# Two-layer encoder: gated convolution, windowed attention, squared-ReLU MLPs, RMS norms

A Trainium2 kernel in raw Bass, and a series of changes to it. Each change is traced through the code, then its result is given.

The kernel keeps the 512-token activations transposed in `xs` and streams 1024 by 128 weight units from DRAM through four `raw` slots. Each unit and each input to its products is split into a high and a low part, by the Scalar engine (`w_h`, `a_h`, `h_h`) and the Vector engine (`w_l`, `a_l`, `h_l`), and the Tensor engine adds three products per k-tile into the PSUM banks in `dense`. Unit 0 is split in four two-k-tile pieces so that the first products can start early: `piece_hi` and `piece_split` count the first three pieces, `w_hi` and `w_split` the last. Every engine runs its own program, with runtime loops over chunks and head pairs, and counting semaphores such as `raw_in`, `w_split`, `unit_done` and `taken` order accesses across engines. The SP queue refills a `raw` slot only after `w_split` shows that the slot's previous unit has been split.

## The inputs

The reference program's inputs, by name, type and shape:

~~~text
x: float32 [1, 512, 1024]
norm_mix: float32 [2, 1024]
conv_w_in: float32 [1, 1024, 3072]
conv_w: float32 [1, 3, 1024]
conv_w_out: float32 [1, 1024, 1024]
attn_w_qkv: float32 [1, 1024, 3072]
attn_rpb: float32 [1, 16, 15, 31]
attn_w_o: float32 [1, 1024, 1024]
norm_mlp: float32 [2, 1024]
mlp_w_up: float32 [2, 1024, 4096]
mlp_w_down: float32 [2, 4096, 1024]
norm_final: float32 [1024]
~~~

## The kernel

This version passes the check below.

~~~python
import concourse.bass as bass
from concourse import mybir
from contextlib import ExitStack
P = 128
D = 1024
SEQ = 512
KT = D // P
HEADS = 16
HD = D // HEADS
ROWS, GW, WIN = 8, 64, 16
CHUNKS = 4
EPS = 1e-6
U_CV = 0
U_B = U_CV + 2 * KT
U_OUT = U_B + KT
U_MLP0 = U_OUT + KT
U_ATT = U_MLP0 + CHUNKS * 2 * KT
U_WO = U_ATT + 3 * KT
U_MLP1 = U_WO + KT
U_END = U_MLP1 + CHUNKS * 2 * KT
AHEAD = 2
KEYS = [(0, 23), (8, 31), (24, 31), (40, 24)]
HALVES = [(0, 1), (2, 3)]
CHUNKS_OF = [[(ROWS * c0, P), (ROWS * c0 + P, ROWS * nk - P)] for c0, nk in KEYS]
PROB_W = max(2 * ROWS * (KEYS[a][1] + KEYS[b][1]) for a, b in HALVES)
BIAS_W = ROWS * (23 + 31 + 24)
MASKED = -1e30
def encoder(nc, x, weights, small, rpb, out):
    f32, f32r = mybir.dt.float32, mybir.dt.float32r
    ALU, ACT = mybir.AluOpType, mybir.ActivationFunctionType
    ctx = ExitStack()
    with ctx:
        def sb(name, shape, dt=f32):
            return ctx.enter_context(nc.sbuf_tensor(name, shape, dt))
        def sem(name):
            return ctx.enter_context(nc.semaphore(name))
        xs = sb("xs", [P, KT, SEQ])
        a_h = sb("a_h", [P, KT, SEQ], f32r)
        a_l = sb("a_l", [P, KT, SEQ], f32r)
        h_h = sb("h_h", [P, KT, SEQ], f32r)
        h_l = sb("h_l", [P, KT, SEQ], f32r)
        raw = [sb(f"raw{s}", [P, KT, P]) for s in range(4)]
        w_h = [sb(f"w_h{s}", [P, KT, P], f32r) for s in range(4)]
        w_l = [sb(f"w_l{s}", [P, KT, P], f32r) for s in range(4)]
        par = sb("par", [P, 8 * KT])
        bias = sb("bias", [P, HEADS, BIAS_W])
        BIAS_AT = [0, 8 * 23, 8 * 23, 8 * 54]
        ones = sb("ones", [P, P])
        ident = sb("ident", [P, P])
        squares = sb("squares", [P, 3 * SEQ])
        ssq = squares[:, 0:SEQ]
        sq = [squares[:, SEQ * (s + 1):SEQ * (s + 2)] for s in range(2)]
        head_bias = [squares[:, BIAS_W * s:BIAS_W * (s + 1)] for s in range(2)]
        rstd = sb("rstd", [P, SEQ])
        ev = [sb(f"ev{s}", [P, SEQ]) for s in range(2)]
        ev2 = [sb(f"ev2{s}", [P, SEQ]) for s in range(2)]
        diag = ev2[1]
        qT, kT, vT = ev[0], ev[1], ev2[0]
        shared = sb("shared", [P, 2 * PROB_W + 3 * 1024])
        zc = shared[:, 0:4096].rearrange("p (m t) -> p m t", m=KT)
        zp = shared[:, 4096:4096 + 528]
        prob = [shared[:, PROB_W * n:PROB_W * (n + 1)] for n in range(2)]
        probT = [shared[:, 2 * PROB_W + 1024 * n:2 * PROB_W + 1024 * (n + 1)] for n in range(2)]
        v_sb = shared[:, 2 * PROB_W + 2048:2 * PROB_W + 3072].rearrange("p (c f) -> p c f", c=8)
        tok = sb("tok", [P, 5, 4])
        stat = sb("stat", [P, 2, 4, 4])
        bank = [ctx.enter_context(nc.psum_tensor(f"bank{b}", [P, 512], f32)) for b in range(8)]
        dense = bank[0:4]
        score, tposed = bank[2:4], bank[4:6]
        vtr = bank[6:8]
        misc = bank[6]
        sums, spread = bank[7][:, 0:4], bank[6]
        def score_at(half, n):
            first, width = (0 if n == 0 else ROWS * KEYS[HALVES[half][0]][1]), ROWS * KEYS[HALVES[half][n]][1]
            return slice(first, first + width)
        def prob_at(half, par_, n):
            at = score_at(half, n)
            offset = par_ * PROB_W // 2
            return slice(offset + at.start, offset + at.stop)
        scratch = nc.dram_tensor("bias_rows", [HEADS, ROWS, 31, ROWS], f32, kind="Internal").ap()
        raw_in = [sem(f"raw_in{s}") for s in range(4)]
        w_hi = sem("w_hi")
        w_split = sem("w_split")
        unit_done = sem("unit_done")
        taken = sem("taken")
        x_in = [sem(f"x_in{m}") for m in range(KT)]
        par_in = sem("par_in")
        rows_in = sem("rows_in")
        bias_in = sem("bias_in")
        sq_done = sem("sq_done")
        ssq_added = sem("ssq_added")
        ssq_zero = sem("ssq_zero")
        a_hi = sem("a_hi")
        a_ready = sem("a_ready")
        ssq_done = sem("ssq_done")
        diag_ready = sem("diag_ready")
        spread_done = sem("spread_done")
        rstd_ready = sem("rstd_ready")
        piece_hi = sem("piece_hi")
        piece_split = sem("piece_split")
        var_ready = sem("var_ready")
        std_ready = sem("std_ready")
        y_ready = sem("y_ready")
        square_ready = sem("square_ready")
        inv_ready = sem("inv_ready")
        pt_ready_o = sem("pt_ready_o")
        banks_zero = sem("banks_zero")
        h_hi = sem("h_hi")
        h_ready = sem("h_ready")
        const_ready = sem("const_ready")
        pad_zero = sem("pad_zero")
        masks = sem("masks")
        bias_ready = sem("bias_ready")
        v_ready = sem("v_ready")
        vtr_done = sem("vtr_done")
        s_done, s_free, neg_ready = (sem(n) for n in ("s_done", "s_free", "neg_ready"))
        exp_done, p_ready, t_done, pt_ready, pv_done = (
            sem(n) for n in ("exp_done", "p_ready", "t_done", "pt_ready", "pv_done"))
        out_ready = sem("out_ready")
        stored = sem("stored")
        chain = sem("chain")
        def gain(n, m):
            return par[:, n * KT + m:n * KT + m + 1]
        def tap(n, m):
            return par[:, (5 + n) * KT + m:(5 + n) * KT + m + 1]
        def landed(v, i=0, per=4):
            if per == 3:
                n = v - U_ATT
                return n % 3, 16 * (U_ATT // 4 + n // 3 + i + 1)
            if v < U_WO:
                return v % 4, 16 * (v // 4 + i + 1)
            n = v - U_WO
            before = U_ATT // 4 + (KT if n % 4 < 3 else 0)
            return n % 4, 16 * (before + n // 4 + i + 1)
        X_FINAL = [None, U_OUT, U_ATT - KT, U_WO, U_END - KT]
        block = ctx.enter_context(nc.Block())
        def adds_before(n):
            return KT * n - min(n, 1)
        @block.sync
        def _(sp):
            def load(u, v, i=0, per=4):
                slot, _ = landed(v, i, per)
                if v >= 3:
                    sp.wait_ge(w_split, u - 2)
                sp.dma_start(raw[slot][:], weights[bass.ds(u, 1), :, :].rearrange("u p n -> (u p) n")
                             .rearrange("p (k n) -> p k n", k=KT)).then_inc(raw_in[slot], 16)
            sp.dma_start(par[:], small).then_inc(par_in, 16)
            sp.dma_start(xs[:, 0, :], x[0]).then_inc(x_in[0], 16)
            load(0, 0)
            for m in range(1, KT):
                sp.dma_start(xs[:, m, :], x[m]).then_inc(x_in[m], 16)
            load(1, 1)
            load(2, 2)
            load(3, 3)
            for r in range(ROWS):
                sp.dma_start(scratch[:, r, :, :], rpb[:, :, 7 - r:15 - r]).then_inc(rows_in, 16)
            for g in range(4):
                with sp.Fori(4 * g + 1, 4 * g + 5) as i:
                    for s in range(4):
                        load(4 * i + s, 4 + s, i - 1)
                sp.wait_ge(rows_in, 16 * ROWS)
                sp.wait_ge(masks, 1)
                for c in range(4 * g, 4 * g + 4):
                    for blk in (0, 1, 3):
                        col = WIN * blk + c
                        start = min(max(col - WIN // 2, 0), GW - WIN)
                        at, first = start - KEYS[blk][0], start - col + WIN - 1
                        dst = bias[8 * c:8 * c + 8, :, BIAS_AT[blk] + 8 * at:BIAS_AT[blk] + 8 * at + 128]
                        src = scratch[:, :, first:first + WIN, :].rearrange("h r c k -> r h (c k)")
                        sp.dma_start(dst, src).then_inc(bias_in, 16)
            with sp.Fori(17, U_ATT // 4) as i:
                for s in range(4):
                    load(4 * i + s, 4 + s, i - 1)
            with sp.Fori(0, KT) as i:
                for s in range(3):
                    load(3 * i + (U_ATT + s), U_ATT + s, i, 3)
            with sp.Fori(0, (U_END - U_WO) // 4) as i:
                for s in range(4):
                    load(4 * i + (U_WO + s), U_WO + s, i)
            for m in range(KT):
                sp.wait_ge(out_ready, m + 1)
                sp.dma_start(out[m], zc[:, m, :]).then_inc(stored, 16)
            sp.wait_ge(stored, 16 * KT)
        @block.gpsimd
        def _(pool):
            pool.memset(ones[:], 1.0).then_inc(const_ready, 1)
            pool.memset(ident[:], 0.0).then_inc(const_ready, 1)
            pool.wait_ge(const_ready, 2)
            pool.affine_select(out=ident[:], in_=ident[:], compare_op=ALU.not_equal, fill=1.0, base=0,
                               pattern=[[-1, P]], channel_multiplier=1).then_inc(const_ready, 1)
            for m in range(KT):
                pool.wait_ge(x_in[m], 16)
                pool.tensor_tensor(zc[:, m, :], xs[:, m, :], xs[:, m, :], ALU.mult).then_inc(sq_done, 1)
            pool.memset(zp, 0.0).then_inc(pad_zero, 1)
            pool.memset(bias[:], MASKED).then_inc(masks, 1)
            def sum_squares(n):
                pool.wait_ge(ssq_done, n)
                if n == 3:
                    pool.wait_ge(s_free, HEADS)
                pool.memset(ssq, 0.0).then_inc(ssq_zero, 1)
                pool.wait_ge(ssq_zero, n)
                for m in range(KT if n < 4 else KT - 1):
                    pool.wait_ge(sq_done, KT * n + m + 1)
                    if m:
                        pool.wait_ge(ssq_added, adds_before(n) + m)
                    pool.tensor_tensor(ssq, ssq, sq[m % 2], ALU.add).then_inc(ssq_added, 1)
            def copy_bias(par_, head):
                pool.tensor_copy(head_bias[par_], bias[:, bass.ds(head, 1), :].rearrange("p a k -> p (a k)")
                                 ).then_inc(bias_ready, 1)
            for n in range(1, 5):
                sum_squares(n)
                if n == 2:
                    pool.wait_ge(ssq_done, 3)
                    pool.wait_ge(bias_in, 16 * 3 * WIN)
                    copy_bias(0, 0)
                    copy_bias(1, 1)
                    with pool.Fori(1, KT) as j:
                        for par_ in range(2):
                            pool.wait_ge(s_free, 2 * j)
                            copy_bias(par_, 2 * j + par_)
        def mlp_start(n):
            return U_MLP0 if n == 0 else U_MLP1
        def h_before(n):
            return KT if n == 0 else KT * (1 + CHUNKS + 1)
        @block.tensor
        def _(pe):
            def product(u, slot, bank, hi, lo, ready=None, free=3, ks=range(KT), pieces=False):
                if not pieces:
                    pe.wait_ge(w_split, u + 1)
                if free is not None:
                    pe.wait_ge(taken, u - free)
                for k in ks:
                    if pieces and k % 2 == 0:
                        if k < KT - 2:
                            pe.wait_ge(piece_split, k // 2 + 1)
                        else:
                            pe.wait_ge(w_split, 1)
                    if ready is not None:
                        pe.wait_ge(ready[0], ready[1] + (k + 1))
                    nc.tensor.matmul(dense[bank][:], w_h[slot][:, k, :], hi[:, k, :], start=k == 0, stop=False)
                    nc.tensor.matmul(dense[bank][:], w_h[slot][:, k, :], lo[:, k, :], start=False, stop=False)
                    last = nc.tensor.matmul(dense[bank][:], w_l[slot][:, k, :], hi[:, k, :], start=False,
                                            stop=k == KT - 1)
                if KT - 1 in ks:
                    last.then_inc(unit_done, 1)
            def sum_over_features(n):
                pe.wait_ge(ssq_added, adds_before(n + 1))
                for t in range(4):
                    last = nc.tensor.matmul(sums[:, t:t + 1], ssq[:, P * t:P * t + P], ones[:, 0:1],
                                            start=True, stop=True)
                last.then_inc(ssq_done, 1)
            def spread_rstd(n):
                pe.wait_ge(diag_ready, n + 1)
                nc.tensor.matmul(spread[:], ones[:], diag[:], start=True, stop=True).then_inc(spread_done, 1)
            def products(first, count, hi, lo, ready=None, norm=None, start=0):
                if norm is not None:
                    product(first, 0, 0, hi, lo, ready)
                    sum_over_features(norm)
                    product(first + 1, 1, 1, hi, lo)
                    spread_rstd(norm)
                    product(first + 2, 2, 2, hi, lo)
                    product(first + 3, 3, 3, hi, lo)
                    start = 1
                with pe.Fori(start, count // 4) as i:
                    for s in range(4):
                        product(first + 4 * i + s, s, s, hi, lo, ready if s == 0 else None)
            pe.wait_ge(const_ready, 3)
            for _ in range(11):
                nc.tensor.matmul(bank[5][:, 0:P], ones[:], ident[:], start=True, stop=True)
            product(0, 0, 0, a_h, a_l, (a_ready, 0), None, pieces=True)
            product(1, 1, 1, a_h, a_l, None, None)
            sum_over_features(0)
            product(2, 2, 2, a_h, a_l, None, None)
            spread_rstd(0)
            product(3, 3, 3, a_h, a_l, None, None)
            products(U_CV, 2 * KT, a_h, a_l, start=1)
            products(U_B, KT, a_h, a_l)
            products(U_OUT, KT, h_h, h_l, (h_ready, 0))
            def mlp(n, norm):
                def chunk(c, first=None):
                    u = mlp_start(n) + 2 * KT * c
                    products(u, KT, a_h, a_l, (a_ready, KT * norm) if first is not None else None, first)
                    products(u + KT, KT, h_h, h_l, (h_ready, h_before(n) + KT * c))
                chunk(0, norm)
                with pe.Fori(1, CHUNKS) as c:
                    chunk(c)
            mlp(0, 1)
            def scores(half, pair):
                if half == 0:
                    pe.wait_ge(taken, 3 * pair + (U_ATT + 3))
                pe.wait_ge(s_free, 2 * pair + half)
                for n, b in enumerate(HALVES[half]):
                    c0, nk = KEYS[b]
                    for par_ in range(2):
                        rows = slice(HD * par_, HD * par_ + HD)
                        last = nc.tensor.matmul(score[par_][:, score_at(half, n)], qT[rows, P * b:P * b + P],
                                                kT[rows, ROWS * c0:ROWS * (c0 + nk)], start=True, stop=True)
                last.then_inc(s_done, 1)
            def transposes(half, pair):
                pe.wait_ge(p_ready, 2 * pair + (half + 1))
                pe.wait_ge(pt_ready, 2 * pair + half)
                pe.wait_ge(pt_ready_o, 2 * pair + half)
                for par_ in range(2):
                    for n, b in enumerate(HALVES[half]):
                        at = prob_at(half, par_, n).start
                        for c, (_, width) in enumerate(CHUNKS_OF[b]):
                            t = 2 * n + c
                            last = nc.tensor.transpose(tposed[par_][0:width, P * t:P * t + P],
                                                       prob[half][:, at + P * c:at + P * c + width], ident[:])
                last.then_inc(t_done, 1)
            def values(half, pair):
                pe.wait_ge(pt_ready, 2 * pair + (half + 1))
                pe.wait_ge(pt_ready_o, 2 * pair + (half + 1))
                if half == 0:
                    pe.wait_ge(v_ready, pair + 1)
                for n, b in enumerate(HALVES[half]):
                    for c in range(2):
                        for par_ in range(2):
                            rows = slice(HD * par_, HD * par_ + HD)
                            at = 512 * par_ + P * (2 * n + c)
                            last = nc.tensor.matmul(misc[rows, P * b:P * b + P], v_sb[:, 2 * b + c, rows],
                                                    probT[half][:, at:at + P], start=c == 0, stop=c == 1)
                last.then_inc(pv_done, 1)
            def value_transposes(pair):
                pe.wait_ge(taken, 3 * pair + (U_ATT + 1))
                pe.wait_ge(h_ready, pair + KT * (1 + CHUNKS))
                for c in range(2):
                    for b in range(4):
                        at, width = CHUNKS_OF[b][c]
                        last = nc.tensor.transpose(vtr[c][0:width, P * b:P * b + P], vT[:, at:at + width], ident[:])
                last.then_inc(vtr_done, 1)
            attn_tiles = (h_ready, KT * (1 + CHUNKS))
            def pair_step(pair, u):
                product(u, 0, 0, a_h, a_l, None, 0)
                value_transposes(pair)
                scores(0, pair)
                product(u + 1, 1, 1, a_h, a_l, None, 2)
                scores(1, pair)
                transposes(0, pair)
                product(u + 2, 2, 0, a_h, a_l, None, 1)
                transposes(1, pair)
                values(0, pair)
                values(1, pair)
            def last_pair(pair):
                def part(s, ks):
                    product(U_WO + s, s, s, h_h, h_l, attn_tiles, None, ks)
                pe.wait_ge(taken, U_WO)
                part(0, range(3))
                value_transposes(pair)
                scores(0, pair)
                part(0, range(3, KT - 1))
                scores(1, pair)
                part(1, range(2))
                transposes(0, pair)
                part(1, range(2, KT - 1))
                pe.wait_ge(s_free, 2 * pair + 2)
                part(2, range(2))
                transposes(1, pair)
                values(0, pair)
                part(2, range(2, 4))
                values(1, pair)
                part(2, range(4, KT - 1))
            product(U_ATT, 0, 0, a_h, a_l, (a_ready, 2 * KT))
            sum_over_features(2)
            product(U_ATT + 1, 1, 1, a_h, a_l)
            spread_rstd(2)
            product(U_ATT + 2, 2, 2, a_h, a_l)
            pe.wait_ge(banks_zero, 3)
            with pe.Fori(0, KT - 1) as j:
                pair_step(j, 3 * j + (U_ATT + 3))
            last_pair(KT - 1)
            for s in range(3):
                product(U_WO + s, s, s, h_h, h_l, attn_tiles, None, [KT - 1])
            product(U_WO + 3, 3, 3, h_h, h_l)
            products(U_WO, KT, h_h, h_l, start=1)
            mlp(1, 3)
            sum_over_features(4)
            spread_rstd(4)
        @block.scalar
        def _(act):
            def split_hi(v, vc=None, i=0, per=4, idle=False):
                vc = v if vc is None else vc
                slot, count = landed(vc, i, per)
                act.wait_ge(raw_in[slot], count)
                if vc >= 3 and not idle:
                    act.wait_ge(unit_done, v - 2)
                nc.scalar.activation(w_h[slot][:], raw[slot][:], ACT.Copy).then_inc(w_hi, 1)
            def square(n, m):
                if m < 2:
                    act.wait_ge(ssq_done, n)
                else:
                    act.wait_ge(ssq_added, adds_before(n) + m - 1)
                nc.scalar.activation(sq[m % 2], xs[:, m, :], ACT.Square).then_inc(sq_done, 1)
            def split_x(n, m):
                if n:
                    act.wait_ge(taken, X_FINAL[n] + m + 1)
                else:
                    act.wait_ge(x_in[m], 16)
                if n == 4:
                    square(n, m)
                dst = a_h if n < 4 else zc
                nc.scalar.activation(dst[:, m, :], xs[:, m, :], ACT.Copy, scale=gain(n, m)).then_inc(a_hi, 1)
                if 0 < n < 4:
                    square(n, m)
            def root(n):
                act.wait_ge(var_ready, n + 1)
                nc.scalar.activation(tok[:, 1, :], tok[:, 0, :], ACT.Sqrt).then_inc(std_ready, 1)
            def second_hi(m, ready, count, func):
                act.wait_ge(ready, count)
                nc.scalar.activation(h_h[:, m, :], ev[m % 2][:], func).then_inc(h_hi, 1)
            act.wait_ge(const_ready, 1)
            nc.scalar.activation(tok[:, 4, :], ones[:, 0:4], ACT.Copy)
            act.wait_ge(par_in, 16)
            for k in range(KT):
                split_x(0, k)
                if k % 2 == 0:
                    if k == 0:
                        act.wait_ge(raw_in[0], 16)
                    nc.scalar.activation(w_h[0][:, k:k + 2, :], raw[0][:, k:k + 2, :], ACT.Copy
                                         ).then_inc(piece_hi if k < KT - 2 else w_hi, 1)
            split_hi(1)
            split_hi(2)
            root(0)
            for u in range(U_CV + 1, U_B):
                split_hi(u + AHEAD)
            for m in range(KT):
                split_hi(U_B + m + AHEAD, U_B + m + AHEAD)
                second_hi(m, y_ready, m + 1, ACT.Copy)
            for m in range(KT):
                split_hi(U_OUT + m + AHEAD, U_OUT + m + AHEAD)
                split_x(1, m)
            def mlp(n, norm):
                def chunk(c, first=False, last=False):
                    u = mlp_start(n) + 2 * KT * c
                    i = 4 * c
                    for m in range(KT):
                        vc = mlp_start(n) + m + AHEAD
                        split_hi(u + (m + AHEAD), vc, i)
                        if first and m == 0:
                            root(norm)
                        second_hi(m, taken, u + (m + 1), ACT.Square)
                    for m in range(KT):
                        vc = mlp_start(n) + KT + m + AHEAD
                        if not (last and n == 1 and m >= KT - AHEAD):
                            split_hi(u + (KT + m + AHEAD), vc, i)
                        if last:
                            split_x(norm + 1, m)
                chunk(0, first=True)
                with act.Fori(1, CHUNKS - 1) as c:
                    chunk(c)
                chunk(CHUNKS - 1, last=True)
            mlp(0, 1)
            def pair_step(pair, u):
                hi = lambda s: split_hi(u + (s + AHEAD), U_ATT + 3 + s + AHEAD, pair, 3)
                if u is not None:
                    hi(0)
                else:
                    split_hi(U_WO + AHEAD)
                act.wait_ge(vtr_done, pair + 1)
                for c in range(2):
                    last = nc.scalar.activation(v_sb.rearrange("p (b c) f -> p b c f", c=2)[:, :, c, :],
                                                vtr[c][:].rearrange("p (b f) -> p b f", b=4), ACT.Copy)
                last.then_inc(v_ready, 1)
                def exps(half):
                    act.wait_ge(neg_ready, 2 * pair + (half + 1))
                    for par_ in range(2):
                        for n in range(2):
                            t = prob[half][:, prob_at(half, par_, n)]
                            q = 2 * par_ + n
                            last = nc.scalar.activation(t, t, ACT.Exp, bias=stat[:, half, 1, q:q + 1],
                                                        accum_out=stat[:, half, 2, q:q + 1])
                    last.then_inc(exp_done, 1)
                def evacuate(half):
                    act.wait_ge(t_done, 2 * pair + (half + 1))
                    nc.scalar.activation(probT[half][:, 0:512], tposed[0][:], ACT.Copy).then_inc(pt_ready, 1)
                if u is not None:
                    hi(1)
                else:
                    split_hi(U_WO + 3, idle=True)
                exps(0)
                if u is not None:
                    hi(2)
                exps(1)
                evacuate(0)
                evacuate(1)
                act.wait_ge(pv_done, 2 * pair + 2)
                nc.scalar.activation(h_h[:, bass.ds(pair, 1), :].rearrange("p a t -> p (a t)"), misc[:],
                                     ACT.Copy).then_inc(h_hi, 1)
            for s in range(3):
                split_hi(U_ATT + s + AHEAD, None, 0, 3)
                if s == 0:
                    root(2)
            with act.Fori(0, KT - 1) as j:
                pair_step(j, 3 * j + (U_ATT + 3))
            pair_step(KT - 1, None)
            for m in range(KT):
                if m > 1:
                    split_hi(U_WO + m + AHEAD)
                split_x(3, m)
            mlp(1, 3)
            root(4)
        @block.vector
        def _(dve):
            steps = [0]
            def link(instruction):
                steps[0] = steps[0] + 1
                instruction.then_inc(chain, 1)
                dve.wait_ge(chain, steps[0])
            def split_lo(v, vc, i=0, per=4):
                slot, _ = landed(vc, i, per)
                dve.wait_ge(w_hi, v + 1)
                nc.vector.tensor_tensor(w_l[slot][:], raw[slot][:], w_h[slot][:].bitcast(f32),
                                        ALU.subtract).then_inc(w_split, 1)
            def split_x(n, m):
                dve.wait_ge(a_hi, KT * n + m + 1)
                nc.vector.scalar_tensor_tensor(out=a_l[:, m, :], in0=xs[:, m, :], scalar=gain(n, m),
                                               in1=a_h[:, m, :].bitcast(f32), op0=ALU.mult,
                                               op1=ALU.subtract).then_inc(a_ready, 1)
            def inverse_rms(n):
                dve.wait_ge(ssq_done, n + 1)
                nc.vector.tensor_scalar(tok[:, 0, :], sums, 1.0 / D, EPS, ALU.mult, ALU.add).then_inc(var_ready, 1)
                dve.wait_ge(std_ready, n + 1)
                link(nc.vector.reciprocal(tok[:, 2, :], tok[:, 1, :]))
                link(nc.vector.tensor_tensor(tok[:, 3, :], tok[:, 2, :], tok[:, 2, :], ALU.mult))
                link(nc.vector.scalar_tensor_tensor(out=tok[:, 3, :], in0=tok[:, 3, :], scalar=-0.5,
                                                    in1=tok[:, 0, :], op0=ALU.mult, op1=ALU.mult))
                link(nc.vector.scalar_tensor_tensor(out=tok[:, 3, :], in0=tok[:, 3, :], scalar=1.5,
                                                    in1=tok[:, 2, :], op0=ALU.add, op1=ALU.mult))
                for t in range(4):
                    last = nc.vector.tensor_scalar(diag[:, P * t:P * t + P], ident[:], tok[:, 3, t:t + 1], None,
                                                   ALU.mult)
                last.then_inc(diag_ready, 1)
                if n == 0:
                    split_lo(3, 3)
                    split_lo(4, 4)
                dve.wait_ge(spread_done, n + 1)
                if n < 4:
                    nc.vector.tensor_copy(rstd[:], spread[:]).then_inc(rstd_ready, 1)
                    dve.wait_ge(rstd_ready, n + 1)
            def scaled(u, bank, dst):
                dve.wait_ge(unit_done, u + 1)
                nc.vector.tensor_tensor(dst, dense[bank][:], rstd[:], ALU.mult).then_inc(taken, 1)
            def residual(u, bank, m):
                dve.wait_ge(unit_done, u + 1)
                nc.vector.tensor_tensor(xs[:, m, :], dense[bank][:], xs[:, m, :], ALU.add).then_inc(taken, 1)
            dve.wait_ge(par_in, 16)
            for k in range(KT):
                split_x(0, k)
                if k % 2 == 0:
                    if k < KT - 2:
                        dve.wait_ge(piece_hi, k // 2 + 1)
                    else:
                        dve.wait_ge(w_hi, 1)
                    nc.vector.tensor_tensor(w_l[0][:, k:k + 2, :], raw[0][:, k:k + 2, :],
                                            w_h[0][:, k:k + 2, :].bitcast(f32), ALU.subtract
                                            ).then_inc(piece_split if k < KT - 2 else w_split, 1)
            split_lo(1, 1)
            for m in range(2, KT):
                dve.wait_ge(sq_done, m + 1)
                if m >= 4:
                    dve.wait_ge(ssq_added, m - 3)
                nc.vector.tensor_tensor(zc[:, m % 2, :], zc[:, m % 2, :], zc[:, m, :],
                                        ALU.add).then_inc(ssq_added, 1)
            dve.wait_ge(ssq_added, KT - 2)
            nc.vector.tensor_tensor(ssq, zc[:, 0, :], zc[:, 1, :], ALU.add).then_inc(ssq_added, 1)
            split_lo(2, 2)
            inverse_rms(0)
            dve.wait_ge(pad_zero, 1)
            for m in range(KT):
                u = U_CV + 2 * m
                if m > 1:
                    split_lo(u + 2, u + 2)
                scaled(u, u % 4, ev[0][:])
                if m:
                    split_lo(u + 3, u + 3)
                scaled(u + 1, (u + 1) % 4, ev[1][:])
                dve.wait_ge(taken, u + 2)
                link(nc.vector.tensor_tensor(zp[:, 8:520], ev[0][:], ev[1][:], ALU.mult))
                nc.vector.tensor_copy(zp[:, 1:8], zp[:, 512:519])
                link(nc.vector.tensor_copy(zp[:, 520:527], zp[:, 9:16]))
                link(nc.vector.tensor_scalar(ev2[0][:], zp[:, 0:512], tap(0, m), None, ALU.mult))
                link(nc.vector.scalar_tensor_tensor(out=ev2[1][:], in0=zp[:, 8:520], scalar=tap(1, m),
                                                    in1=ev2[0][:], op0=ALU.mult, op1=ALU.add))
                link(nc.vector.scalar_tensor_tensor(out=zc[:, m, :], in0=zp[:, 16:528], scalar=tap(2, m),
                                                    in1=ev2[1][:], op0=ALU.mult, op1=ALU.add))
            for m in range(KT):
                u = U_B + m
                split_lo(u + 2, u + 2)
                scaled(u, m % 4, ev2[m % 2][:])
                dve.wait_ge(taken, u + 1)
                nc.vector.tensor_tensor(ev[m % 2][:], ev2[m % 2][:], zc[:, m, :], ALU.mult).then_inc(y_ready, 1)
                dve.wait_ge(y_ready, m + 1)
                dve.wait_ge(h_hi, m + 1)
                nc.vector.tensor_tensor(h_l[:, m, :], ev[m % 2][:], h_h[:, m, :].bitcast(f32),
                                        ALU.subtract).then_inc(h_ready, 1)
            for m in range(KT):
                u = U_OUT + m
                split_lo(u + 2, u + 2)
                residual(u, m % 4, m)
                split_x(1, m)
            def mlp(n, norm):
                def chunk(c, first=False, last=False):
                    u = mlp_start(n) + 2 * KT * c
                    i = 4 * c
                    for m in range(KT):
                        split_lo(u + (m + AHEAD), mlp_start(n) + m + AHEAD, i)
                        if first and m == 0:
                            inverse_rms(norm)
                        tile = h_before(n) + KT * c + (m + 1)
                        dve.wait_ge(unit_done, u + (m + 1))
                        nc.vector.scalar_tensor_tensor(out=ev[m % 2][:], in0=dense[m % 4][:], scalar=0.0,
                                                       in1=rstd[:], op0=ALU.max, op1=ALU.mult).then_inc(taken, 1)
                        dve.wait_ge(taken, u + (m + 1))
                        nc.vector.tensor_tensor(ev2[m % 2][:], ev[m % 2][:], ev[m % 2][:],
                                                ALU.mult).then_inc(square_ready, 1)
                        dve.wait_ge(square_ready, tile - (KT if n == 0 else 2 * KT))
                        dve.wait_ge(h_hi, tile)
                        nc.vector.tensor_tensor(h_l[:, m, :], ev2[m % 2][:], h_h[:, m, :].bitcast(f32),
                                                ALU.subtract).then_inc(h_ready, 1)
                    for m in range(KT):
                        if not (last and n == 1 and m >= KT - AHEAD):
                            split_lo(u + (KT + m + AHEAD), mlp_start(n) + KT + m + AHEAD, i)
                        residual(u + (KT + m), m % 4, m)
                        if last and norm < 3:
                            split_x(norm + 1, m)
                chunk(0, first=True)
                with dve.Fori(1, CHUNKS - 1) as c:
                    chunk(c)
                chunk(CHUNKS - 1, last=True)
            for b in tposed:
                nc.vector.memset(b[:], 0.0).then_inc(banks_zero, 1)
            mlp(0, 1)
            def soft_scores(half, pair):
                done = 2 * pair + (half + 1)
                dve.wait_ge(s_done, done)
                dve.wait_ge(bias_ready, 2 * pair + 2)
                nc.vector.memset(stat[:, half, 2, :], 0.0)
                for par_ in range(2):
                    for n, b in enumerate(HALVES[half]):
                        q = 2 * par_ + n
                        last = nc.vector.tensor_tensor_reduce(
                            out=prob[half][:, prob_at(half, par_, n)], in0=score[par_][:, score_at(half, n)],
                            in1=head_bias[par_][:, BIAS_AT[b]:BIAS_AT[b] + ROWS * KEYS[b][1]],
                            scale=1.0, scalar=-3e38, op0=ALU.add, op1=ALU.max,
                            accum_out=stat[:, half, 0, q:q + 1])
                last.then_inc(s_free, 1)
                dve.wait_ge(s_free, done)
                nc.vector.tensor_scalar(stat[:, half, 1, :], stat[:, half, 0, :], -1.0, None,
                                        ALU.mult).then_inc(neg_ready, 1)
            def normalise(half, pair):
                done = 2 * pair + (half + 1)
                dve.wait_ge(exp_done, done)
                nc.vector.reciprocal(stat[:, half, 3, :], stat[:, half, 2, :]).then_inc(inv_ready, 1)
                dve.wait_ge(inv_ready, done)
                for par_ in range(2):
                    for n in range(2):
                        t = prob[half][:, prob_at(half, par_, n)]
                        q = 2 * par_ + n
                        last = nc.vector.tensor_scalar(t, t, stat[:, half, 3, q:q + 1], None, ALU.mult)
                last.then_inc(p_ready, 1)
            def evacuate(half, pair):
                dve.wait_ge(t_done, 2 * pair + (half + 1))
                nc.vector.tensor_copy(probT[half][:, 512:1024], tposed[1][:]).then_inc(pt_ready_o, 1)
            def take_v(u):
                scaled(u, 0, vT[:])
            def take_q(u):
                dve.wait_ge(unit_done, u + 1)
                nc.vector.scalar_tensor_tensor(out=qT[:], in0=dense[1][:], scalar=HD ** -0.5, in1=rstd[:],
                                               op0=ALU.mult, op1=ALU.mult).then_inc(taken, 1)
            def take_k(u, bank_=0):
                scaled(u, bank_, kT[:])
            def pair_step(pair, u):
                lo = lambda s: split_lo(u + (s + AHEAD), U_ATT + 3 + s + AHEAD, pair, 3)
                if u is not None:
                    lo(0)
                    dve.wait_ge(vtr_done, pair + 1)
                    take_v(u)
                else:
                    split_lo(U_WO + AHEAD, U_WO + AHEAD)
                soft_scores(0, pair)
                if u is not None:
                    lo(1)
                else:
                    split_lo(U_WO + 3, U_WO + 3)
                normalise(0, pair)
                soft_scores(1, pair)
                if u is not None:
                    take_q(u + 1)
                    lo(2)
                normalise(1, pair)
                evacuate(0, pair)
                if u is not None:
                    take_k(u + 2)
                evacuate(1, pair)
                dve.wait_ge(h_hi, pair + (KT * (1 + CHUNKS) + 1))
                high = h_h[:, bass.ds(pair, 1), :].rearrange("p a t -> p (a t)").bitcast(f32)
                low = h_l[:, bass.ds(pair, 1), :].rearrange("p a t -> p (a t)")
                nc.vector.tensor_tensor(low, misc[:], high, ALU.subtract).then_inc(h_ready, 1)
            split_lo(U_ATT + 2, U_ATT + 2, 0, 3)
            inverse_rms(2)
            take_v(U_ATT)
            split_lo(U_ATT + 3, U_ATT + 3, 0, 3)
            take_q(U_ATT + 1)
            nc.vector.memset(vtr[1][:], 0.0).then_inc(banks_zero, 1)
            take_k(U_ATT + 2, 2)
            split_lo(U_ATT + 4, U_ATT + 4, 0, 3)
            with dve.Fori(0, KT - 1) as j:
                pair_step(j, 3 * j + (U_ATT + 3))
            pair_step(KT - 1, None)
            for m in range(KT):
                if m > 1:
                    split_lo(U_WO + m + AHEAD, U_WO + m + AHEAD)
                residual(U_WO + m, m % 4, m)
                split_x(3, m)
            mlp(1, 3)
            dve.wait_ge(sq_done, 5 * KT)
            dve.wait_ge(ssq_added, adds_before(5) - 1)
            nc.vector.tensor_tensor(ssq, ssq, sq[(KT - 1) % 2], ALU.add).then_inc(ssq_added, 1)
            inverse_rms(4)
            for m in range(KT):
                dve.wait_ge(a_hi, 4 * KT + m + 1)
                nc.vector.tensor_tensor(zc[:, m, :], zc[:, m, :], spread[:], ALU.mult).then_inc(out_ready, 1)
def kernel(x, norm_mix, conv_w_in, conv_w, conv_w_out, attn_w_qkv, attn_rpb, attn_w_o, norm_mlp,
           mlp_w_up, mlp_w_down, norm_final):
    import numpy as np
    import concourse.bacc as bacc
    from concourse.bass_utils import run_bass_kernel_spmd
    def units(w, rows, cols):
        block = w[P * KT * rows:P * KT * (rows + 1), P * cols:P * (cols + 1)]
        return block.reshape(KT, P, P).transpose(1, 0, 2).reshape(P, KT * P)
    w_in, w_qkv = conv_w_in[0], attn_w_qkv[0]
    order = []
    for m in range(KT):
        order += [units(w_in, 0, KT + m), units(w_in, 0, 2 * KT + m)]
    order += [units(w_in, 0, m) for m in range(KT)]
    order += [units(conv_w_out[0], 0, m) for m in range(KT)]
    def mlp_units(n):
        for c in range(CHUNKS):
            yield from (units(mlp_w_up[n], 0, KT * c + m) for m in range(KT))
            yield from (units(mlp_w_down[n], c, m) for m in range(KT))
    order += mlp_units(0)
    for j in range(KT):
        order += [units(w_qkv, 0, 2 * KT + j), units(w_qkv, 0, j), units(w_qkv, 0, KT + j)]
    order += [units(attn_w_o[0], 0, m) for m in range(KT)]
    order += mlp_units(1)
    weights = np.stack(order)
    x_t = x[0].reshape(ROWS, GW, D).transpose(2, 1, 0).reshape(KT, P, SEQ)
    vectors = [norm_mix[0], norm_mlp[0], norm_mix[1], norm_mlp[1], norm_final, *conv_w[0]]
    small = np.stack(vectors).reshape(8, KT, P).transpose(2, 0, 1).reshape(P, 8 * KT)
    arrays = {"x": x_t, "weights": weights, "small": small, "rpb": attn_rpb[0].transpose(0, 2, 1)}
    arrays = {name: np.ascontiguousarray(a) for name, a in arrays.items()}
    nc = bacc.Bacc("TRN2", target_bir_lowering=False, num_devices=1)
    args = [nc.dram_tensor(name, a.shape, mybir.dt.from_np(a.dtype), kind="ExternalInput").ap()
            for name, a in arrays.items()]
    out = nc.dram_tensor("out", (KT, P, SEQ), mybir.dt.float32, kind="ExternalOutput").ap()
    encoder(nc, *args, out)
    got = run_bass_kernel_spmd(nc, [arrays], core_ids=[0]).results[0]["out"]
    return np.ascontiguousarray(got.reshape(D, GW, ROWS).transpose(2, 1, 0).reshape(1, SEQ, D))
~~~

## The check

Each version is built for the chip and then run in the instruction-level simulator with its race detector on. The run must end, and the outputs must be finite and agree with the reference within bounds. A version can fail by a data race (a PSUM bank conflict among them), a semaphore race, a deadlock, NaN or inf, wrong values, a read of memory that it has not written, or a refusal by the build. The simulator fills memory that was never written with NaN and refuses most reads of bytes that still belong to an earlier tile.

## Change 1, to the kernel above

~~~diff
--- before.py
+++ after.py
@@ -189,6 +189,11 @@
             pool.affine_select(out=ident[:], in_=ident[:], compare_op=ALU.not_equal, fill=1.0, base=0,
                                pattern=[[-1, P]], channel_multiplier=1).then_inc(const_ready, 1)
             for m in range(KT):
+                if m < KT // 2 - 1:
+                    pool.wait_ge(piece_hi, m + 1)
+                    pool.tensor_tensor(w_l[0][:, 2 * m:2 * m + 2, :], raw[0][:, 2 * m:2 * m + 2, :],
+                                       w_h[0][:, 2 * m:2 * m + 2, :].bitcast(f32), ALU.subtract
+                                       ).then_inc(piece_split, 1)
                 pool.wait_ge(x_in[m], 16)
                 pool.tensor_tensor(zc[:, m, :], xs[:, m, :], xs[:, m, :], ALU.mult).then_inc(sq_done, 1)
             pool.memset(zp, 0.0).then_inc(pad_zero, 1)
~~~

The change has the Pool engine subtract the first three pieces of `w_l[0]` and increment `piece_split`, while the Vector engine's loop stays as printed. Two things are to be checked: whether every write to a piece of `w_l[0]` is ordered against any other access to the same bytes, and whether each `piece_split` count that `product` waits for implies that the matching piece is complete.

At `m` = 0, 1, 2 Pool waits on `pool.wait_ge(piece_hi, m + 1)` and writes `w_l[0][:, 2 * m:2 * m + 2, :]`. At `k` = 0, 2, 4 the Vector engine waits on `dve.wait_ge(piece_hi, k // 2 + 1)` and writes `w_l[0][:, k:k + 2, :]`. These are the same three pieces, each pair released by the same count. Before its first piece Pool has waited only on `const_ready` and `piece_hi`, and Vector only on `par_in`, `a_hi` and `piece_hi`. Those are raised by Pool's own start, the Scalar engine and SP, and neither engine waits on `piece_split`. Nothing orders the two writes of `w_l[0][:, 0:2, :]`, which is a data race.

`piece_split` now receives six increments for three pieces. Count 2 can be both engines' piece 0, so `product` at `k` = 2 can read piece 1 unwritten. That second fault comes later, because such a count 2 follows both engines' writes of piece 0. The miscounted wait could give wrong values on a chip.

Verdict: it fails with a data race.

Result: the version failed with a data race.

~~~text
RaceCondition: Single-core race (core 0)
WRITE(w_l0) without proper synchronization with prior op WRITE(w_l0) which is DVE instruction #2, but this WRITE is only synchronized with DVE instructions through #0.
Prior Instruction I-3984 : DVE TensorTensor wait:S[piece_hi]>=1 out=[dt.float32r@w_l0_set:[[1024, 128], [1, 256]]] in=[dt.float32@raw0_set:[[1024, 128], [1, 256]], dt.float32@w_h0_set:[[1024, 128], [1, 256]]] op=AluOpType.subtract  update:S[piece_split]++1
Current Instruction I-453 :  PL TensorTensor wait:S[piece_hi]>=1 out=[dt.float32r@w_l0_set:[[1024, 128], [1, 256]]] in=[dt.float32@raw0_set:[[1024, 128], [1, 256]], dt.float32@w_h0_set:[[1024, 128], [1, 256]]] op=AluOpType.subtract  update:S[piece_split]++1
~~~

## Change 2, to the kernel above

~~~diff
--- before.py
+++ after.py
@@ -189,6 +189,11 @@
             pool.affine_select(out=ident[:], in_=ident[:], compare_op=ALU.not_equal, fill=1.0, base=0,
                                pattern=[[-1, P]], channel_multiplier=1).then_inc(const_ready, 1)
             for m in range(KT):
+                if m < KT // 2 - 1:
+                    pool.wait_ge(piece_hi, m + 1)
+                    pool.tensor_tensor(w_l[0][:, 2 * m:2 * m + 2, :], raw[0][:, 2 * m:2 * m + 2, :],
+                                       w_h[0][:, 2 * m:2 * m + 2, :].bitcast(f32), ALU.subtract
+                                       ).then_inc(piece_split, 1)
                 pool.wait_ge(x_in[m], 16)
                 pool.tensor_tensor(zc[:, m, :], xs[:, m, :], xs[:, m, :], ALU.mult).then_inc(sq_done, 1)
             pool.memset(zp, 0.0).then_inc(pad_zero, 1)
@@ -546,14 +551,11 @@
             dve.wait_ge(par_in, 16)
             for k in range(KT):
                 split_x(0, k)
-                if k % 2 == 0:
-                    if k < KT - 2:
-                        dve.wait_ge(piece_hi, k // 2 + 1)
-                    else:
-                        dve.wait_ge(w_hi, 1)
+                if k == KT - 2:
+                    dve.wait_ge(w_hi, 1)
+                    dve.wait_ge(piece_split, KT // 2 - 1)
                     nc.vector.tensor_tensor(w_l[0][:, k:k + 2, :], raw[0][:, k:k + 2, :],
-                                            w_h[0][:, k:k + 2, :].bitcast(f32), ALU.subtract
-                                            ).then_inc(piece_split if k < KT - 2 else w_split, 1)
+                                            w_h[0][:, k:k + 2, :].bitcast(f32), ALU.subtract).then_inc(w_split, 1)
             split_lo(1, 1)
             for m in range(2, KT):
                 dve.wait_ge(sq_done, m + 1)
~~~

The change moves the first three piece subtractions of `w_l[0]` from the Vector engine to the Pool engine and makes the Vector engine wait on `piece_split` before the last piece. Two things are to be checked: whether each `piece_split` count that `product` waits for implies that the matching piece of `w_l[0]` is written, and whether `load` refills `raw[0]` only after Pool's reads of it.

Unit 0's `product` runs with `pieces=True`: at `k` = 0, 2, 4 it waits for `piece_split` at 1, 2, 3, and at `k` = 6 for `w_split` at 1. Only Pool now increments `piece_split`, once per subtraction at `m` = 0, 1, 2. The Trainium skill ("GPSIMD Engine Reference") states that a Pool instruction completes when all eight cores are done, and that a core starts the next one after its share of the last. Count n therefore means that pieces 0 to n - 1 are written. Vector's `w_split` increment sits on the fourth piece itself.

The refill of `raw[0]` is unit 4, behind `sp.wait_ge(w_split, u - 2)`, a count of 2. The first of those two increments comes from the subtraction that Vector issues after `dve.wait_ge(piece_split, KT // 2 - 1)`, a count of 3. All three Pool reads have ended by then. Scalar rewrites `w_h[0]` for unit 4 behind `unit_done` at 2, which needs unit 0's `product` and so `piece_split` at 3.

No circle forms: Pool waits here on `piece_hi` and `x_in`, which Scalar and SP raise without waiting on Vector or on these subtractions.

Verdict: it passes the check.

Result: the version passed the check.

## Change 3, on top of change 2

~~~diff
--- before.py
+++ after.py
@@ -96,6 +96,7 @@
         diag_ready = sem("diag_ready")
         spread_done = sem("spread_done")
         rstd_ready = sem("rstd_ready")
+        piece_in = sem("piece_in")
         piece_hi = sem("piece_hi")
         piece_split = sem("piece_split")
         var_ready = sem("var_ready")
@@ -146,7 +147,9 @@
                              .rearrange("p (k n) -> p k n", k=KT)).then_inc(raw_in[slot], 16)
             sp.dma_start(par[:], small).then_inc(par_in, 16)
             sp.dma_start(xs[:, 0, :], x[0]).then_inc(x_in[0], 16)
-            load(0, 0)
+            first = weights[0].rearrange("p (k n) -> p k n", k=KT)
+            sp.dma_start(raw[0][:, 0:2, :], first[:, 0:2, :]).then_inc(piece_in, 16)
+            sp.dma_start(raw[0][:, 2:KT, :], first[:, 2:KT, :]).then_inc(raw_in[0], 16)
             for m in range(1, KT):
                 sp.dma_start(xs[:, m, :], x[m]).then_inc(x_in[m], 16)
             load(1, 1)
@@ -420,6 +423,8 @@
                 split_x(0, k)
                 if k % 2 == 0:
                     if k == 0:
+                        act.wait_ge(piece_in, 16)
+                    elif k == 2:
                         act.wait_ge(raw_in[0], 16)
                     nc.scalar.activation(w_h[0][:, k:k + 2, :], raw[0][:, k:k + 2, :], ACT.Copy
                                          ).then_inc(piece_hi if k < KT - 2 else w_hi, 1)
~~~

The change loads unit 0 with two DMAs, the first two k-tiles signalling the new `piece_in` and the rest `raw_in[0]`, and has the Scalar engine wait for each. Two things are to be checked: whether every read of `raw[0]` follows the wait for the DMA that wrote those bytes, and whether the `raw_in[0]` counts that `landed` gives still match the loads into that slot.

The first DMA writes `raw[0][:, 0:2, :]` and adds 16 to `piece_in`; the second writes `raw[0][:, 2:KT, :]` and adds 16 to `raw_in[0]`. Scalar copies k-tiles 0 and 1 after `act.wait_ge(piece_in, 16)`. Its copies at `k` = 2, 4, 6 all follow `act.wait_ge(raw_in[0], 16)` in its program. Pool reads pieces 0, 1, 2 after `piece_hi` reaches 1, 2, 3, each raised by the matching Scalar copy, and Vector reads k-tiles 6 and 7 after `dve.wait_ge(w_hi, 1)`, raised by the copy at `k` = 6. Every read is behind the DMA that wrote its bytes.

Unit 0 still adds exactly 16 to `raw_in[0]`, since the other DMA counts on its own semaphore. For unit 4, `landed` gives 16 * (4 // 4 + 0 + 1) = 32, which is 16 plus that load's 16, and later loads into the slot add 16 each. The unit 4 load waits for `w_split` at 2. Vector raises `w_split` only after `w_hi` 1 and `piece_split` 3, both behind the two DMA waits, so both halves have landed and been read.

Verdict: it passes the check.

Result: the version passed the check.

## Change 4, on top of change 2

~~~diff
--- before.py
+++ after.py
@@ -553,7 +553,6 @@
                 split_x(0, k)
                 if k == KT - 2:
                     dve.wait_ge(w_hi, 1)
-                    dve.wait_ge(piece_split, KT // 2 - 1)
                     nc.vector.tensor_tensor(w_l[0][:, k:k + 2, :], raw[0][:, k:k + 2, :],
                                             w_h[0][:, k:k + 2, :].bitcast(f32), ALU.subtract).then_inc(w_split, 1)
             split_lo(1, 1)
~~~

The change removes the Vector engine's wait on `piece_split` before it subtracts the last piece of `w_l[0]` and increments `w_split`. Two things are to be checked: whether `product` reads each piece of `w_l[0]` only after Pool has written it, and whether the `w_split` wait in `load` still orders the refill of `raw[0]` after Pool's reads of it.

`product` for unit 0 waits for `piece_split` at 1, 2 and 3 before `k` = 0, 2 and 4. In the version it starts from, Pool alone increments that semaphore, on its three subtractions in order. Before `k` = 6 it waits for `w_split` at 1, which Vector attaches to its own write of the last piece. The reads of `w_l[0]` stay ordered.

The refill of `raw[0]` is unit 4, issued after `sp.wait_ge(w_split, u - 2)`, a count of 2. Vector supplies both increments: the last piece, after `w_hi` 1, and `split_lo(1, 1)`, after `w_hi` 2. Up to there Vector waits only on `par_in`, `a_hi` and `w_hi`, and Scalar raises `a_hi` and `w_hi` without waiting on any of Pool's subtractions. Scalar can finish all of unit 0's high parts, and Vector can bring `w_split` to 2, while Pool has not yet read `raw[0][:, 0:2, :]`. The DMA then writes the whole of `raw[0]` unordered against that read. Pool could subtract unit 0's high part from unit 4's weights, so this is a data race.

Verdict: it fails with a data race.

Result: the version failed with a data race.

~~~text
RaceCondition: Single-core race (core 0)
WRITE(raw0) without proper synchronization with prior op READ(raw0) which is Pool instruction #9, but this WRITE is only synchronized with Pool instructions through #5. The current op is SDMA packets on HWDGE queue of SP (qSPDynamicHW) engines 0,1,2,3,4,5,6,7,8,9,10,11,12,13,14,15 (#21 on engine 0).
Prior Instruction I-453 :  PL TensorTensor wait:S[piece_hi]>=1 out=[dt.float32r@w_l0_set:[[1024, 128], [1, 256]]] in=[dt.float32@raw0_set:[[1024, 128], [1, 256]], dt.float32@w_h0_set:[[1024, 128], [1, 256]]] op=AluOpType.subtract  update:S[piece_split]++1
[cut]
~~~

## Change 5, on top of change 3

~~~diff
--- before.py
+++ after.py
@@ -423,8 +423,6 @@
                 split_x(0, k)
                 if k % 2 == 0:
                     if k == 0:
-                        act.wait_ge(piece_in, 16)
-                    elif k == 2:
                         act.wait_ge(raw_in[0], 16)
                     nc.scalar.activation(w_h[0][:, k:k + 2, :], raw[0][:, k:k + 2, :], ACT.Copy
                                          ).then_inc(piece_hi if k < KT - 2 else w_hi, 1)
~~~

The change removes the Scalar engine's wait on `piece_in` and moves its wait on `raw_in[0]` from the third k-tile to the first, leaving both DMAs in place. Two things are to be checked: whether `raw_in[0]` reaching 16 implies that `raw[0][:, 0:2, :]` has landed, and whether that one wait covers the reads of `raw[0][:, 2:KT, :]` by the later pieces.

SP issues the DMA into `raw[0][:, 0:2, :]` first and the one into `raw[0][:, 2:KT, :]` second, on the same queue. The slowest dimension of each side is 128 rows, so each DMA is spread over k = 16 engines. The Trainium skill ("DMA: Bandwidth & Descriptors") states that each engine consumes its ring in order, and that its semaphore increment is a strongly ordered write, landing only after every earlier write from that engine. With k = 16 the sequencer adds nothing itself, so `raw_in[0]` at 16 holds one increment from each engine, behind that engine's share of both DMAs. The next load on `raw_in[0]`, unit 4, waits for `w_split` at 2 and cannot supply any of these counts. K-tiles 0 and 1 have landed.

`act.wait_ge(raw_in[0], 16)` at `k` = 0 precedes Scalar's copies at `k` = 0, 2, 4, 6 in its program, and the count never falls. Pool's reads follow those copies through `piece_hi`, and Vector's through `w_hi`. `piece_in` reaches 16 with no waiter, which blocks nothing.

Verdict: it passes the check.

Result: the version passed the check.
